# A change to a kernel

A Trainium2 kernel in raw Bass. Each change is traced through the code before it is run; then its result is given, and at the end why.

## The inputs

From the reference program:

~~~python
D_MODEL = 1024
BATCH = 1
SEQ = 1024
DEPTH = 1
GRID_W = 64
CTX_LEN = 256
CHUNK = 128
GMLP_HEADS = 4
GMLP_W = D_MODEL // 2
GMLP_DH = GMLP_W // GMLP_HEADS
MLSTM_HEADS = 4
MLSTM_W = D_MODEL // 2
MLSTM_DH = MLSTM_W // MLSTM_HEADS
D_MIX = GMLP_W + MLSTM_W
CONV_W = 3
N_EXPERTS = 16
EC_FACTOR = 2
D_EXPERT = 2 * D_MODEL
EPS = 1e-6
U_COL = 0
VG_COL = GMLP_W
Q_COL = 2 * GMLP_W
O_COL = Q_COL + MLSTM_W
K_COL = O_COL + MLSTM_W
PROJ_W = K_COL + 2 * MLSTM_W + 4 * MLSTM_HEADS
kernel_name = 'hybrid_gmlp_mlstm_expert_choice_dit_block'
_drawn_inputs = setup_inputs
def setup_inputs(seed: int = 0) -> dict:
    key = jax.random.key(seed)
    ks = jax.random.split(key, 22)
    nrm = lambda k, shape, s: jax.random.normal(k, shape, jnp.float32) * s
    f_bias = jnp.linspace(3.0, 6.0, MLSTM_HEADS, dtype=jnp.float32)
    return {
        'x': nrm(ks[0], (BATCH, SEQ, D_MODEL), 1.0),
        'c': nrm(ks[1], (BATCH, D_MODEL), 1.0),
        'ctx': nrm(ks[2], (BATCH, CTX_LEN, D_MODEL), 1.0),
        'c_ctx': nrm(ks[3], (D_MODEL,), 1.0),
        'w_mod': nrm(ks[4], (DEPTH, D_MODEL, 6 * D_MODEL), 0.5 * D_MODEL ** -0.5),
        'b_mod': nrm(ks[5], (DEPTH, 6 * D_MODEL), 0.02),
        'norm_mix_g': 1.0 + nrm(ks[6], (DEPTH, D_MODEL), 0.02),
        'w_in': nrm(ks[7], (DEPTH, D_MODEL, PROJ_W), D_MODEL ** -0.5),
        'conv_q': nrm(ks[8], (DEPTH, CONV_W, MLSTM_W), CONV_W ** -0.5),
        'conv_k': nrm(ks[9], (DEPTH, CONV_W, MLSTM_W), CONV_W ** -0.5),
        'b_igate': nrm(ks[10], (DEPTH, 2, MLSTM_HEADS), 0.1),
        'b_fgate': f_bias + nrm(ks[11], (DEPTH, 2, MLSTM_HEADS), 0.1),
        'gmlp_ws': nrm(ks[12], (DEPTH, GMLP_HEADS, CHUNK, CHUNK), CHUNK ** -0.5),
        'gmlp_bs': 1.0 + nrm(ks[13], (DEPTH, GMLP_HEADS, CHUNK), 0.02),
        'mlstm_norm_g': 1.0 + nrm(ks[14], (DEPTH, MLSTM_W), 0.02),
        'w_out': nrm(ks[15], (DEPTH, D_MIX, D_MODEL), D_MIX ** -0.5),
        'norm_ffn_g': 1.0 + nrm(ks[16], (DEPTH, D_MODEL), 0.02),
        'w_router': nrm(ks[17], (DEPTH, D_MODEL, N_EXPERTS), D_MODEL ** -0.5),
        'w_gate_e': nrm(ks[18], (DEPTH, N_EXPERTS, D_MODEL, D_EXPERT), D_MODEL ** -0.5),
        'w_up_e': nrm(ks[19], (DEPTH, N_EXPERTS, D_MODEL, D_EXPERT), D_MODEL ** -0.5),
        'w_down_e': nrm(ks[20], (DEPTH, N_EXPERTS, D_EXPERT, D_MODEL), D_EXPERT ** -0.5),
        'final_g': 1.0 + nrm(ks[21], (D_MODEL,), 0.02),
    }
def setup_inputs(seed=0):
    import zlib
    import numpy as np
    out = dict(_drawn_inputs(seed))
    spreads = {}
    factors = {'ctx': 16.374,
     'norm_mix_g': 7.75,
     'b_igate': 64.0,
     'gmlp_bs': 8.0,
     'mlstm_norm_g': 8.0,
     'norm_ffn_g': 8.0,
     'final_g': 7.372}
    for name, (base, spread) in spreads.items():
        noise = np.random.default_rng([zlib.crc32(name.encode()), seed]).standard_normal(out[name].shape)
        drawn = base * np.exp(spread * noise) if base else spread * noise
        out[name] = jnp.asarray(drawn.astype(out[name].dtype))
    for name, factor in factors.items():
        out[name] = (out[name] * factor).astype(out[name].dtype)
    return out
~~~

## The kernel

This version passes the check below. Parts that the changes do not touch are left out, as marked.

~~~python
import math
import concourse.bass as bass
from contextlib import ExitStack
from concourse import mybir
ALU = mybir.AluOpType
ACT = mybir.ActivationFunctionType
AX = mybir.AxisListType
F32 = mybir.dt.float32
F32R = mybir.dt.float32r
BF16 = mybir.dt.bfloat16
U32 = mybir.dt.uint32
P = 128
# ... lines 13 to 15 left out
def hybrid_block(nc, x, c, ctx, c_ctx, w_mod, b_mod, norm_mix_g, w_in, conv_q, conv_k, b_igate, b_fgate,
                 gmlp_ws, gmlp_bs, mlstm_norm_g, w_out, norm_ffn_g, w_router, w_gate_e, w_up_e,
                 w_down_e, final_g, out, ffn_in, stream, modrows):
    D = x.shape[2]
    T = x.shape[1]
    TC = ctx.shape[1]
    KT = D // P
    NT = T // P
    NTC = TC // P
    NE = w_router.shape[2]
    CAP = 2 * T // NE
    H = gmlp_ws.shape[1]
    W = H * P
    DE = w_gate_e.shape[3]
    ROWS = 32 + H
    TA = TC + T
    V1 = P + 1
    R64 = 2 * H * NT
    LOG_INV_SCALE = 0.5 * math.log(P)
    assert CAP == P and W == 512 and D == 1024 and H == 4 and R64 == 64 and NTC == 2
    xf = x[0]
    cf = ctx[0]
    win = w_in[0].rearrange("(k p) n -> p k n", p=P)
    wmod = w_mod[0].rearrange("(k p) n -> p k n", p=P)
    wout = w_out[0].rearrange("(k p) n -> p k n", p=P)
    Q0, O0, K0 = 2 * W, 3 * W, 4 * W
    V0, G0 = K0 + W, K0 + 2 * W
    MOD_A = 2 * D // W
    MOD_B = 6 * D // W - MOD_A
    MOD_ORDER = [0, 2, 1, 3]
    MBQ = KT // 2
    HW = W // 2
    HP = [K0, K0 + HW, V0, V0 + HW, W, W + HW, 0, HW, Q0, Q0 + HW, O0, O0 + HW]
    HALF = 512
    NH2 = T // HALF
    GROUPS = [("g", h, 0, 0) for h in range(NH2)] + [("k", ct, h, 0) for ct in range(2) for h in range(NH2)]
    WAVE = len(GROUPS)
    GROUPS += [("gc", 0, 0, 0)] + [("kc", ct, 0, 0) for ct in range(2)]
    GROUPS += [("k", ct, h, 1) for ct in (2, 3) for h in range(NH2)] + [("kc", ct, 0, 1) for ct in (2, 3)]
    for hf in range(2):
        GROUPS += [("vc", n, hf, 2 + hf) for n in range(NTC)] + [("v", n, hf, 2 + hf) for n in range(NT)]
    for hf in range(2):
        GROUPS += [("vg", n, hf, 4 + hf) for n in range(NT)]
    for kind, first in (("u", 6), ("q", 8), ("o", 10)):
        GROUPS += [(kind, ct, h, first + ct // 2) for ct in range(H) for h in range(NH2)]
    GAT = {g[0:3]: n for n, g in enumerate(GROUPS)}
    HP_FIRST = [min(n for n, g in enumerate(GROUPS) if g[3] == i) for i in range(len(HP))]
    HP_LAST = [max(n for n, g in enumerate(GROUPS) if g[3] == i) for i in range(len(HP))]
    def pbank(g):
        return g if g < WAVE else (g - WAVE) % 4
    XS = 8
    XR = 4
    MSLOT = 2
    ESLOT = 4
    GUC = DE // W
# ... lines 71 to 77 stand in the diff
        BASE = 16512
        KB = 1024
        SMALL, G2R, RA, HT, YG, KTR, VTR, QVR, YMR, TAIL, TOP = (
            0, 2816, 6912, 39680, 105216, 121600, 137984, 158624, 175008, 191392, 212856)
        HS, SR, KN, WK = HT, HT + 16 * KB, HT + 32 * KB, HT + 48 * KB
        def at(off, name, shape, dt=F32):
            return nc.alloc_sbuf_tensor_at(name, shape, dt, offset=BASE + off)
        def region(a, b):
            top = [a]
            def take(name, shape, dt=F32):
                off = top[0]
                size = math.prod(shape[1:]) * (2 if dt == BF16 else 4)
                top[0] = off + (size + 31) // 32 * 32
                assert top[0] <= b, (name, top[0], b)
                return at(off, name, shape, dt)
            return take
        def sem(name):
            return es.enter_context(nc.semaphore(name))
        sm = region(SMALL, G2R)
        ident = sm("ident", [P, P])
        ones = sm("ones", [P, P])
        vcol = sm("vcol", [P, P])
        scol = sm("scol", [P, KT, 2])
        mod = sm("mod", [P, 2 * KT, 2])
        amix = sm("amix", [P, KT, 2])
        stat = sm("stat", [P, 4, 16])
        idx_f = sm("idx_f", [P, NE])
        idx_u = sm("idx_u", [P, NE], U32)
        gatec = sm("gatec", [P, NE])
        epsc = sm("epsc", [P, 1])
        floorc = sm("floorc", [P, 1])
        identb = sm("identb", [P, P], BF16)
        gbias = sm("gbias", [P, 1])
        g2row = at(G2R, "g2row", [P, D])
        vecs = at(G2R, "vecs", [P, P])
        wsraw = at(G2R + 512, "wsraw", [P, H, P])
        wsT = at(G2R, "wsT", [P, H, P])
        bsb = at(G2R + 2 * KB, "bsb", [P, H, P])
        bdm = at(G2R, "bdm", [P, H, P], F32R)
        bdf = at(G2R + 2 * KB, "bdf", [P, H, P], F32R)
        hpr = [at(RA + i * 16 * KB, f"hpr{i}", [P, KT, HW]) for i in range(2)]
        hpl = [at(RA + i * 16 * KB, f"hpl{i}", [P, KT, HW], F32R) for i in range(2)]
        hph = [at(RA + i * 16 * KB + 8 * KB, f"hph{i}", [P, KT, HW], F32R) for i in range(2)]
        ring = at(RA, "ring", [P, MSLOT, KT, W])
        hTr = at(HT, "hTr", [P, KT, T])
        hTl = at(HT, "hTl", [P, KT, T], F32R)
        hTh = at(HT + 32 * KB, "hTh", [P, KT, T], F32R)
        hcr = at(YG, "hcr", [P, KT, TC])
        hcl = at(YG, "hcl", [P, KT, TC], F32R)
        hch = at(YG + 8 * KB, "hch", [P, KT, TC], F32R)
        moda = [at(o, f"moda{n}", [P, KT, W]) for n, o in enumerate((HT + 32 * KB, HT + 48 * KB, KTR, QVR))]
        wgr = at(VTR, "wgr", [P, KT, P])
        wgl = at(VTR, "wgl", [P, KT, P], F32R)
        wgh = at(VTR + 4 * KB, "wgh", [P, KT, P], F32R)
        mrow = at(VTR + 8 * KB, "mrow", [2, MOD_A, W])
        xs = [at(o + i % 4 * 4 * KB, f"xs{i}", [P, D]) for i, o in enumerate([YMR] * 4 + [RA + 16 * KB] * 4)]
# ... lines 134 to 140 left out
        ygTh = at(RA + 16 * KB, "ygTh", [P, H, T], F32R)
        ymTl = at(YMR, "ymTl", [P, H, T], F32R)
        ymTh = [at(VTR + ((NTC + n) * H * V1 * 4 + 31) // 32 * 32, f"ymTh{n}", [P, H, P], F32R) for n in range(NT)]
        wor = [at(o, f"wor{n}", [P, KT, W]) for n, o in enumerate((RA, KTR))]
        wol = [at(o, f"wol{n}", [P, KT, W], F32R) for n, o in enumerate((RA, KTR))]
        woh = [at(o, f"woh{n}", [P, KT, W], F32R) for n, o in enumerate((KN, SR))]
        mbw = at(YMR, "mbw", [P, 3, 2, W])
        macc = at(YMR + 12 * KB, "macc", [P, 2, W])
# ... lines 149 to 163 left out
        tl = region(TAIL, TOP)
# ... lines 165 to 167 left out
        knc = at(TAIL, "knc", [P, NTC, H, P])
        vwc = at(TAIL + 4 * KB, "vwc", [P, NTC, H, V1])
        sel = at(TAIL, "sel", [P, 2 * NT, P], F32R)
# ... lines 171 to 204 left out
        x2 = [at(o, f"x2_{i}", [P, D]) for i, o in enumerate((QVR + 12 * KB, VTR))]
        h2 = at(WK, "h2", [P, 2, D])
        h2T = at(WK + 8 * KB, "h2T", [P, 2, KT, P])
        oq = region(QVR, YMR)
        grow = oq("grow", [P, D])
        a2row = oq("a2row", [P, D])
        b2row = oq("b2row", [P, D])
        ffng = at(WK + 12 * KB, "ffng", [P, D])
        ot = region(TAIL, TOP)
        wr = ot("wr", [P, KT, NE])
        aff = ot("aff", [P, NT // 2, 2, 32])
        eaff = ot("eaff", [P, NT, NE])
        lgT = ot("lgT", [NE, NT, P])
# ... lines 218 to 223 left out
        topm = ot("topm", [P, NE])
        xe = at(HS, "xe", [P, D])
        xeh = at(HS + 4 * KB, "xeh", [P, KT, P], F32R)
        xel = at(HS + 8 * KB, "xel", [P, KT, P], F32R)
        yw = at(HS + 12 * KB, "yw", [P, D])
        wh = at(YG, "wh", [P, 4, KT * W // 2], F32R)
        wlv = [at(o, f"wl{i}", [P, KT * W // 2], F32R)[:] for i, o in enumerate((VTR, VTR + 8 * KB, YMR, YMR + 8 * KB))]
        hidh = at(WK, "hidh", [P, DE // P, P], F32R)
        hidl = at(WK + 8 * KB, "hidl", [P, DE // P, P], F32R)
        ring2 = at(SR, "ring2", [P, ESLOT - MSLOT, KT, W])
# ... lines 234 to 236 left out
        fgrow = eq("fgrow", [P, D])
        tok = eq("tok", [P, D])
        ev = region(VTR + 16 * KB, QVR)
# ... lines 240 to 266 left out
        gains_in = sem("gains_in")
# ... lines 268 to 334 left out
        x2_out = [sem(f"x2_out{i}") for i in range(2)]
        h2_out = [sem(f"h2_out{i}") for i in range(2)]
        h2_t = sem("h2_t")
        h2_c = sem("h2_c")
        rt_done = sem("rt_done")
        lg_c = sem("lg_c")
        lg_t = sem("lg_t")
        ex_arg = sem("ex_arg")
        ex_done = sem("ex_done")
        aff_ready = sem("aff_ready")
        aff_t = sem("aff_t")
        top_ready = sem("top_ready")
        top_t = sem("top_t")
        idx_ready = sem("idx_ready")
        e_in = [sem(f"e_in{i}") for i in range(ESLOT)]
        hi_done = sem("hi_done")
        lo_done = sem("lo_done")
        mm_done = sem("mm_done")
        idxg_ready = sem("idxg_ready")
        xe_in = sem("xe_in")
        xe_t = sem("xe_t")
        xeh_done = sem("xeh_done")
        xel_done = sem("xel_done")
        sil_done = sem("sil_done")
        hid_done = sem("hid_done")
        hid_t = sem("hid_t")
        hidh_done = sem("hidh_done")
        hidl_done = sem("hidl_done")
        yw_done = sem("yw_done")
        added = sem("added")
        gate_ready = sem("gate_ready")
        fin_in = [sem(f"fin_in{i}") for i in range(NT)]
        froot_ready = sem("froot_ready")
        fin_ready = sem("fin_ready")
        out_in = sem("out_in")
        tok_sum = sem("tok_sum")
        tok_sq = sem("tok_sq")
        tok_root = sem("tok_root")
        tok_ready = sem("tok_ready")
        tok_out = sem("tok_out")
        def chain(eng, s):
            n = [0]
            def link(ins):
                n[0] += 1
                ins.then_inc(s, 1)
                eng.wait_ge(s, n[0])
            return link
# ... lines 382 to 388 stand in the diff
            n = KT * W // 2
            return v[:, m % 2 * n:(m % 2 + 1) * n]
        VROW = {}
        row = 0
        for name, n in (("b_mod", 6 * KT), ("c", KT), ("c_ctx", KT), ("mix_g", KT),
                        ("conv_q", 3 * H), ("conv_k", 3 * H), ("mlstm_g", H)):
            VROW[name] = row
            row += n
        NVEC = row
        HEAD_PE = "r0 t0 t1 t2 t3 t4 c0 r1 t5 t6 c1 t7 t8 t9 r2".split()
        HEAD_ACT = "t0 t1 t2 t3 e0 e1 t4 e2 t5 e3 e4 t6 t7 g t8 t9 e5 e6 e7 e8 e9 w".split()
        HEAD_DVE = "t0 t1 t2 t3 r0 e0 e1 t4 e2 e3 c0 t5 e4 t6 t7 g t8 t9 r1 e5 e6 c1 e7 e8 e9".split()
        STEPS = [(j, d) for j in range(NT) for d in range(2)]
        NS = len(STEPS)
        NSU = NS - 2
        def chunk(s):
            j, d = STEPS[s]
            return j if d == 0 else NT - 1 - j
        ORDER = [chunk(s) for s in range(NT, NS)]
        WO_TURN = [(0, 0), (0, 2), (1, 0), (1, 2), (0, 4), (0, 6), (1, 4), (1, 6)]
        ROOTS = [[slice(2, 6)], [slice(0, 2), slice(6, 8)]]
        assert sorted(ORDER[0:4]) == [2, 3, 4, 5]
        def obank(t):
            return 6 if t == 0 else 2 * (t % 2)
        def hbank(n):
            return 4 + n % 2 if n < 4 else 6
        def col(kind, d, c0):
            a = "UWE".index(kind) * R64 + 32 * d + c0
            return cols[:, a:a + 8 * (H - 1) + 1:8]
        def ctx_col(d, n):
            a = 3 * R64 + n * ROWS + 32 * d
            return cols[:, a:a + H]
        def num_view(b):
            return ps[:, 4 + b, 0:2 * V1].rearrange("p (a v) -> p a v", v=V1)
        XS_TURNS = [len(range(i, NTC + NT, XS)) for i in range(XS)]
        def tbank(t):
            return 2 * (t % 3)
        block = es.enter_context(nc.Block())
        @block.gpsimd
        def _(pool):
            link = chain(pool, pool_step)
            def head_consts():
                link(pool.memset(ident[:], 0.0))
                link(pool.affine_select(out=ident[:], in_=ident[:], compare_op=ALU.not_equal, fill=1.0, base=0,
                                        pattern=[[-1, P]], channel_multiplier=1))
                pool.memset(ones[:], 1.0)
                pool.memset(epsc[:], EPS)
# ... lines 436 to 463 left out
                                          base=0, pattern=[[0, H], [sign, P]], channel_multiplier=-sign)
            link(last)
            pool.sem_inc(consts_in, 1)
            pool.wait_ge(xt_ready, NTC + NT)
            pool.wait_ge(mod_in[MOD_A - 1], 16)
            def mod_load(q):
                i, k = q // MBQ, 2 * (q % MBQ)
                if q >= 3:
                    pool.wait_ge(mb_done, q - 2)
                pool.dma_start(mbw[:, q % 3], wmod[:, k:k + 2, (MOD_A + i) * W:(MOD_A + i + 1) * W])\
                    .then_inc(x_in[q % 3], 16)
            for q in range(3):
                mod_load(q)
            pool.wait_ge(ws_t, 1)
            pool.dma_start(bsb[:], gmlp_bs[0].partition_broadcast(P)).then_inc(bs_in, 16)
            pool.wait_ge(pj_done, GAT["gc", 0, 0] + 1)
            pool.memset(vt[:, :, :, P:V1], 1.0).then_inc(consts_in, 1)
            for q in range(3, MOD_B * MBQ):
                mod_load(q)
            pool.wait_ge(modb_done, MOD_B - 1)
            pool.dma_start(macc[0:MOD_B, 0, :], b_mod[0, MOD_A * W:(MOD_A + MOD_B) * W].rearrange("(i n) -> i n", n=W))\
                .then_inc(bs_in, 16)
            pool.wait_ge(modb_ready, 1)
            pool.dma_start(modrows.rearrange("a (i n) -> (a i) n", n=W), macc[0:MOD_B, 0, :]).then_inc(modrows_out, 16)
            pool.wait_ge(cols_ready, 1)
            pool.wait_ge(pj_free, GAT["v", NT - 1, 1] + 1)
            for s in range(NSU):
                d, c0 = STEPS[s][1], chunk(s)
                if s >= 2:
                    pool.wait_ge(su_done, s - 1)
                else:
                    pool.wait_ge(pj_done, len(GROUPS))
                w = col("W", d, c0).unsqueeze(2).to_broadcast([P, H, V1])
                pool.tensor_tensor(vw[:, s % 2], vt[:, NTC + c0], w, ALU.mult).then_inc(vw_done, 1)
            pool.wait_ge(su_done, NSU)
            pool.wait_ge(f_done, NS)
            pool.wait_ge(qs_done, NS)
            pool.dma_start(wr[:], w_router[0].rearrange("(k p) n -> p k n", p=P)).then_inc(op_in, 16)
            for dst, src, s in ((grow, modrows[:, 0:D], op_in), (b2row, modrows[:, D:2 * D], op_in),
                                (a2row, modrows[:, 2 * D:3 * D], op_in), (ffng, norm_ffn_g, op_in),
                                (g2row, modrows[:, 3 * D:4 * D], gains_in)):
                pool.dma_start(dst[:], src[0].partition_broadcast(P)).then_inc(s, 16)
            for t in range(NT):
                if t >= 2:
                    pool.wait_ge(x2_out[t % 2], 16 * (t // 2))
                    pool.wait_ge(h2_ready, t - 1)
# ... lines 510 to 516 stand in the diff
            def gather(e):
                pool.sem_inc(pool_turn, 1)
                pool.indirect_dma_start(
                    out=xe[:, :], out_offset=None, in_=ffn_in,
                    in_offset=bass.IndirectOffsetOnAxis(ap=idx_e[:, 0:1], axis=0)).then_inc(xe_in, 16)
            def scatter(e):
                pool.wait_ge(yw_done, e + 1)
                pool.sem_inc(pool_turn, 1)
                pool.indirect_dma_start(
                    out=stream, out_offset=bass.IndirectOffsetOnAxis(ap=idx_e[:, 1:2], axis=0),
# ... lines 527 to 532 stand in the diff
            with pool.Fori(1, NE - 1) as e:
                scatter(e - 1)
                pool.wait_ge(idxg_ready, e + 2)
                pool.wait_ge(xe_t, 2 * e + 2)
                gather(e + 1)
                pool.wait_ge(added, 16 * e)
            scatter(NE - 2)
            pool.wait_ge(added, 16 * (NE - 1))
# ... lines 541 to 546 stand in the diff
                out=out[0], out_offset=bass.IndirectOffsetOnAxis(ap=idx_u[:, NE - 1:NE], axis=0),
                in_=yw[:, :], in_offset=None).then_inc(tok_out, 16)
            pool.wait_ge(tok_out, 16)
        @block.sync
        def _(sp):
            def half_piece(i):
                if i >= 2:
                    sp.wait_ge(pj_done, HP_LAST[i - 2] + 1)
                sp.dma_start(hpr[i % 2][:], win[:, :, HP[i]:HP[i] + HW]).then_inc(hp_in[i % 2], 16)
            def mod_piece(n):
                a = MOD_ORDER[n] * W
                sp.dma_start(moda[n][:], wmod[:, :, a:a + W]).then_inc(mod_in[n], 16)
            a = MOD_ORDER[0] * W
            sp.dma_start(moda[0][:, 0:KT // 2], wmod[:, 0:KT // 2, a:a + W]).then_inc(mod_in[0], 16)
            sp.wait_ge(mod_in[0], 32)
            mod_piece(1)
            half_piece(0)
            mod_piece(2)
            mod_piece(3)
            sp.wait_ge(xt_ready, XS)
            half_piece(1)
            sp.wait_ge(pj_free, NH2)
            for n, t in enumerate((gi, gf)):
                for d in range(2):
                    r = n * 2 * H + d * H
                    sp.dma_start(ffn_in[r:r + H, :], t[32 * d:32 * d + H, TC:TA]).then_inc(gst_out, 16)
            sp.wait_ge(gst_out, 64)
            for n, t in enumerate((rI, rF)):
                src = ffn_in[n * 2 * H:(n + 1) * 2 * H, :].rearrange("r (c t) -> (r c) t", t=P)
                sp.dma_start(t[:], src).then_inc(gl_in, 16)
            for i in range(2, len(HP)):
                half_piece(i)
            sp.wait_ge(pj_done, HP_LAST[len(HP) - 2] + 1)
            sp.dma_start(wor[0][:], wout[:, :, 0:W]).then_inc(hp_in[0], 16)
            sp.wait_ge(kt_t, NT)
            sp.dma_start(wor[1][:], wout[:, :, W:2 * W]).then_inc(hp_in[1], 16)
            def eslot(m):
                return ring[:, m] if m < MSLOT else ring2[:, m - MSLOT]
            def load(e, m):
                if m < 2 * GUC:
                    w, c0 = (w_gate_e, w_up_e)[m % 2], m // 2 * W
                    src = w[0][e, :, c0:c0 + W].rearrange("(k p) n -> p k n", p=P)
                    dst = eslot(m % ESLOT)
                else:
                    r0 = (m - 2 * GUC) * DK * P
                    src = w_down_e[0][e, r0:r0 + DK * P, :].rearrange("(k p) n -> p k n", p=P)
                    dst = eslot(m % ESLOT).rearrange("p k n -> p (k n)").rearrange("p (k n) -> p k n", k=DK)
                sp.dma_start(dst, src).then_inc(e_in[m % ESLOT], 16)
            for m in range(EC):
                if m < ESLOT:
                    sp.wait_ge(op_done, NT)
                else:
                    sp.wait_ge(lo_done, 2 * (m - ESLOT + 1))
                load(0, m)
            with sp.Fori(1, NE) as e:
# ... lines 602 to 614 stand in the diff
            link = chain(act, act_step)
            rows = {"b_mod": b_mod[0], "c": c[0], "c_ctx": c_ctx, "mix_g": norm_mix_g[0],
                    "conv_q": conv_q[0].rearrange("j n -> (j n)"), "conv_k": conv_k[0].rearrange("j n -> (j n)"),
                    "mlstm_g": mlstm_norm_g[0]}
            for name, v in rows.items():
                n = v.shape[0] // P
                act.dma_start(vecs[VROW[name]:VROW[name] + n, :], v.rearrange("(r p) -> r p", p=P)).then_inc(vecs_in, 16)
            a = MOD_ORDER[0] * W
            act.dma_start(moda[0][:, KT // 2:], wmod[:, KT // 2:, a:a + W]).then_inc(mod_in[0], 16)
            act.dma_start(wsraw[:], gmlp_ws[0].rearrange("h p q -> p h q")).then_inc(ws_in, 16)
            act.wait_ge(vcol_ready, 1)
            act.activation(scol[:].rearrange("p k c -> p c k"),
                           vcol[:, VROW["c"]:VROW["c"] + 2 * KT].rearrange("p (c k) -> p c k", c=2),
                           ACT.Silu).then_inc(scol_ready, 1)
            act.wait_ge(consts_in, 1)
            def token_square(t):
                act.wait_ge(x_in[t % XS], 16 * (t // XS + 1))
                if t >= 1:
                    act.wait_ge(ss_ready, t)
                link(act.activation(raw[:, 1:1 + D], xs[t % XS][:], ACT.Square, accum_out=stat[:, 0, t:t + 1]))
                act.activation(stat[:, 1, t:t + 1], stat[:, 0, t:t + 1], ACT.Sqrt, bias=epsc[:],
                               scale=1.0 / D).then_inc(ss_ready, 1)
            def norm_copy(t):
                act.wait_ge(xt_ready, t + 1)
                hk = KT // 2
                dst = hcr[:, 0:hk, t * P:(t + 1) * P] if t < NTC else hTr[:, 0:hk, (t - NTC) * P:(t - NTC + 1) * P]
                act.activation(dst, ps[:, tbank(t), :].rearrange("p (k t) -> p k t", k=hk), ACT.Copy).then_inc(xt_free_a, 1)
            def gates_high():
                act.wait_ge(gates_in, 8 * 16)
                act.activation(wgh[:], wgr[:], ACT.Copy).then_inc(hp_hi, 1)
            def piece_high(i):
                act.wait_ge(hp_in[i % 2], 16 * (i // 2 + 1))
                act.activation(hph[i % 2][:], hpr[i % 2][:], ACT.Copy).then_inc(hp_hi, 1)
            for what in HEAD_ACT:
                if what == "g":
                    gates_high()
                elif what == "w":
                    piece_high(0)
                else:
                    {"t": token_square, "e": norm_copy}[what[0]](int(what[1:]))
            for k in range(KT):
                act.wait_ge(h_mod, k + 1 if k < KT // 2 else k + 1 + KT // 2)
                act.activation(hTh[:, k], hTr[:, k], ACT.Copy).then_inc(h_hi, 1)
            act.wait_ge(h_mod, 2 * KT)
            act.activation(hch[:], hcr[:], ACT.Copy).then_inc(h_hi, 1)
            act.wait_ge(ws_t, 1)
            act.activation(wsT[:], ps[:, 6, :].rearrange("p (h q) -> p h q", h=H), ACT.Copy).then_inc(wsT_ready, 1)
# ... lines 662 to 848 left out
                act.wait_ge(h2_t, t + 1)
                if t >= 2:
                    act.wait_ge(rt_done, t - 1)
                act.activation(h2T[:, t % 2], two(4, 6).rearrange("p (k t) -> p k t", k=KT),
                               ACT.Copy).then_inc(h2_c, 1)
            def logit_copy(t):
                act.wait_ge(rt_done, t + 1)
                act.activation(lgT[:, ORDER[t], :], ps[0:NE, 7, 0:P], ACT.Copy).then_inc(lg_c, 1)
            for t in range(NT):
                act.wait_ge(x2_ready, t + 1)
                act.dma_start(stream[ORDER[t] * P:(ORDER[t] + 1) * P, :], x2[t % 2][:]).then_inc(x2_out[t % 2], 16)
                if t >= 1:
                    act.wait_ge(ss2_ready, t)
                link(act.activation(h2[:, t % 2], x2[t % 2][:], ACT.Square, accum_out=stat[:, 0, t:t + 1]))
                act.activation(stat[:, 1, t:t + 1], stat[:, 0, t:t + 1], ACT.Sqrt, bias=epsc[:],
                               scale=1.0 / D).then_inc(ss2_ready, 1)
                if t >= 1:
                    act.wait_ge(h2_ready, t)
                    act.dma_start(ffn_in[ORDER[t - 1] * P:(ORDER[t - 1] + 1) * P, :], h2[:, (t - 1) % 2, :]).then_inc(h2_out[(t - 1) % 2], 16)
                    feature_copy(t - 1)
                if t >= 2:
                    logit_copy(t - 2)
                if t + 5 < NT:
                    head_scale(t + 5)
                if t + 3 < NT:
                    gated_high(t + 3)
            act.wait_ge(h2_ready, NT)
            act.dma_start(ffn_in[ORDER[NT - 1] * P:(ORDER[NT - 1] + 1) * P, :], h2[:, (NT - 1) % 2, :]).then_inc(h2_out[(NT - 1) % 2], 16)
            logit_copy(NT - 2)
            feature_copy(NT - 1)
            logit_copy(NT - 1)
            act.wait_ge(ex_arg, 1)
            act.activation(eaff[:], eaff[:], ACT.Exp).then_inc(ex_done, 1)
            def features_high(e, r):
                act.wait_ge(xe_t, 2 * e + r + 1)
                hk = KT // 2
                act.activation(xeh[:, r * hk:(r + 1) * hk], ps[:, 7, :].rearrange("p (k t) -> p k t", k=hk),
                               ACT.Copy).then_inc(xeh_done, 1)
            def split_high(e, m, first):
                if m % 2 == 0:
                    pm = m // 2
                    act.wait_ge(e_in[pm % ESLOT], e * (16 * EC // ESLOT) + 16 * (pm // ESLOT + 1))
                if not first or m >= 4:
                    act.wait_ge(mm_done, e * (2 * EC) + m - 3)
                act.activation(whv[m % 4], eview(m), ACT.Copy).then_inc(hi_done, 1)
            def final_root(t):
# ... lines 895 to 909 stand in the diff
                        if not first or q >= 2:
                            act.wait_ge(hid_done, e * GUC + q - 1)
                        act.activation(sil[:, q % 2], ps[:, 2 * (q % 2), :], ACT.Silu).then_inc(sil_done, 1)
                    if m % 4 == 1 and 9 <= m < 4 * GUC + 6:
                        q = (m - 9) // 4
                        act.wait_ge(hid_t, e * GUC + q + 1)
                        act.activation(hidh[:, 4 * q:4 * q + 4], ps[:, 4, :].rearrange("p (k t) -> p k t", k=4),
                                       ACT.Copy).then_inc(hidh_done, 1)
                    if not last and m in (21, 23):
                        features_high(e + 1, (m - 21) // 2)
            for m in range(4):
                split_high(0, m, True)
            act.wait_ge(idx_ready, 1)
            features_high(0, 0)
            features_high(0, 1)
            expert(0, True, False)
            with act.Fori(1, NE - 1) as e:
                expert(e, False, False)
            expert(NE - 1, False, True)
            for t in range(EARLY, NT):
                final_root(t)
            for n in range(2):
                act.wait_ge(tok_sum, n + 1)
                act.activation(xe[:, n * W:(n + 1) * W], tok[:, n * W:(n + 1) * W], ACT.Square,
                               accum_out=lastst[:, 0, n:n + 1]).then_inc(tok_sq, 1)
            act.wait_ge(tok_sq, 3)
            act.activation(lastst[:, 2, 0:1], lastst[:, 1, 0:1], ACT.Sqrt, bias=epsc[:],
                           scale=1.0 / D).then_inc(tok_root, 1)
        @block.tensor
        def _(pe):
            def mm(o, l, r, start, stop):
                return pe.matmul(o, l, r, start=start, stop=stop)
            def mm3(o, lh, ll, rh, rl, start, stop):
                mm(o, ll, rh, start, False)
                mm(o, lh, rl, False, False)
                return mm(o, lh, rh, False, stop)
            pe.wait_ge(consts_in, 1)
            pe.wait_ge(vecs_in, 16 * 7)
            pe.transpose(ps[:, 4, 0:NVEC], vecs[0:NVEC, :], ident[0:NVEC, 0:NVEC]).then_inc(vec_t, 1)
            def token_tile(t):
                pe.wait_ge(xn_ready, t + 1)
                if t >= 3:
                    pe.wait_ge(xt_free_a, t - 2)
                    pe.wait_ge(xt_free_v, t - 2)
                for k in range(KT):
                    last = pe.transpose(ps[:, tbank(t) + k // 4, k % 4 * P:(k % 4 + 1) * P],
# ... lines 956 to 1175 left out
            def weights_low(n, k):
                pe.wait_ge(wo_lo, WO_TURN.index((n, k // 2 * 2)) + 1)
# ... lines 1178 to 1224 left out
            def route(t):
# ... lines 1226 to 1230 left out
                for k in range(KT):
                    last = mm(ps[0:NE, 7, 0:P], wr[:, k, :], h2T[:, t % 2, k], k == 0, k == KT - 1)
# ... lines 1233 to 1241 left out
            for n in range(NT):
                last = pe.transpose(ps[:, 6, n * NE:(n + 1) * NE], lgT[:, n, :], ident[0:NE, 0:NE])
# ... lines 1244 to 1252 left out
            def features(e, r):
# ... lines 1254 to 1259 left out
                for k in range(hk):
                    last = pe.transpose(ps[:, 7, k * P:(k + 1) * P], xe[:, (r * hk + k) * P:(r * hk + k + 1) * P],
                                        ident[:])
                last.then_inc(xe_t, 1)
            def expert(e, first, last_one):
                pe.wait_ge(xel_done, 2 * e + 2)
                for m in range(2 * EC):
                    pe.wait_ge(hi_done, e * (2 * EC) + m + 1)
                    pm, hf = m // 2, m % 2
                    if pm < 2 * GUC:
# ... lines 1270 to 1279 left out
                        pe.wait_ge(lo_done, e * (2 * EC) + m + 1)
# ... lines 1281 to 1283 left out
                    else:
# ... lines 1285 to 1289 left out
                        for kk in range(hk):
                            for n in range(2):
                                w = whv[m % 4][:, kk * D + n * W:kk * D + (n + 1) * W]
                                mm(ps[:, 5 + n, :], hidh[:, k0 + kk], w, k0 + kk == 0, False)
                                mm(ps[:, 5 + n, :], hidl[:, k0 + kk], w, False, False)
                        pe.wait_ge(lo_done, e * (2 * EC) + m + 1)
                        for kk in range(hk):
                            for n in range(2):
                                last = mm(ps[:, 5 + n, :], hidh[:, k0 + kk],
                                          wlv[m % 4][:, kk * D + n * W:kk * D + (n + 1) * W],
# ... lines 1300 to 1309 left out
                    if not last_one and m in (17, 19):
# ... lines 1311 to 1314 left out
            with pe.Fori(1, NE - 1) as e:
                expert(e, False, False)
            expert(NE - 1, False, True)
        @block.vector
        def _(dve):
# ... lines 1320 to 1322 left out
            def token_norm(t):
                dve.wait_ge(ss_ready, t + 1)
                link(dve.reciprocal(stat[:, 2, t:t + 1], stat[:, 1, t:t + 1]))
                dve.tensor_scalar(xs[t % XS][:], xs[t % XS][:], stat[:, 2, t:t + 1], None,
# ... lines 1327 to 1696 left out
            def normed(t):
                dve.wait_ge(ss2_ready, t + 1)
                link(dve.reciprocal(stat[:, 2, t:t + 1], stat[:, 1, t:t + 1]))
                link(dve.scalar_tensor_tensor(out=h2[:, t % 2], in0=x2[t % 2][:], scalar=stat[:, 2, t:t + 1],
# ... lines 1701 to 1722 left out
            lg = ps[:, 6, 0:NT * NE].rearrange("p (n e) -> p n e", n=NT)
            link(dve.memset(aff[:], 0.0))
            link(dve.tensor_reduce(srt[:, 0, :], lg, AX.X, ALU.max))
            dve.tensor_tensor(eaff[:], lg, srt[:, 0, :].unsqueeze(2).to_broadcast([P, NT, NE]),
# ... lines 1727 to 1730 left out
            for q in range(2):
                n = slice(q * NT // 2, (q + 1) * NT // 2)
                last = dve.tensor_tensor(aff[:, :, q, 0:NE], eaff[:, n],
                                         srt[:, 1, n].unsqueeze(2).to_broadcast([P, NT // 2, NE]), ALU.mult)
# ... lines 1735 to 1752 left out
            ia, ib, va, vb = (topc[:, i, q, 0:NE] for i in range(2) for q in range(2))
            dve.tensor_tensor(gatec[:], va, vb, ALU.max)
            dve.tensor_tensor(topm[:], va, vb, ALU.is_ge)
            link(dve.tensor_tensor(idx_f[:], ia, ib, ALU.subtract))
            link(dve.tensor_tensor(idx_f[:], idx_f[:], topm[:], ALU.mult))
            link(dve.tensor_tensor(idx_u[:], idx_f[:], ib, ALU.add))
            dve.nop().then_inc(idx_ready, 1)
            def gather_index(e):
                dve.tensor_copy(idx_e[:, 0:1], idx_u[:, bass.ds(e, 1)]).then_inc(idxg_ready, 1)
            def features_low(e, r):
                hk = KT // 2
                dve.wait_ge(xeh_done, 2 * e + r + 1)
                dve.tensor_tensor(xel[:, r * hk:(r + 1) * hk], ps[:, 7, :].rearrange("p (k t) -> p k t", k=hk),
                                  xeh[:, r * hk:(r + 1) * hk].bitcast(F32), ALU.subtract).then_inc(xel_done, 1)
            def weighted(e, loop):
                if loop:
                    dve.wait_ge(added, 16 * (e + 0))
                dve.tensor_copy(idx_e[:, 1:2], idx_u[:, bass.ds(e, 1)])
                link2(dve.tensor_copy(gate_e[:, 0:1], gatec[:, bass.ds(e, 1)]), e)
                dve.wait_ge(mm_done, e * (2 * EC) + 2 * EC)
                dve.scalar_tensor_tensor(out=yw[:], in0=two(5, 7), scalar=gate_e[:, 0:1], in1=g2row[:],
                                         op0=ALU.mult, op1=ALU.mult).then_inc(yw_done, 1)
            def link2(ins, e):
                ins.then_inc(gate_ready, 1)
                dve.wait_ge(gate_ready, e + 1)
            def split_low(e, m):
                dve.wait_ge(hi_done, e * (2 * EC) + m + 1)
                dve.tensor_tensor(wlv[m % 4], eview(m), whv[m % 4].bitcast(F32), ALU.subtract).then_inc(lo_done, 1)
            def expert(e, first, last_one, second=False):
                for m in range(2 * EC):
                    if not first or m >= 2:
                        split_low(e, m)
                    if m == 3 and not first:
                        weighted(e - 1, not second)
                    if m == 5 and not last_one:
                        dve.wait_ge(xe_in, e * 16 + 16)
                        gather_index(e + 1)
                    if m % 4 == 3 and 7 <= m < 4 * GUC + 4:
                        q = (m - 7) // 4
                        dve.wait_ge(sil_done, e * GUC + q + 1)
                        if not first or q >= 2:
                            dve.wait_ge(hid_t, e * GUC + q - 1)
                        dve.tensor_tensor(hid[:, q % 2], ps[:, 2 * (q % 2) + 1, :], sil[:, q % 2],
                                          ALU.mult).then_inc(hid_done, 1)
                    if m % 4 == 1 and 9 <= m < 4 * GUC + 6:
                        q = (m - 9) // 4
                        dve.wait_ge(hidh_done, e * GUC + q + 1)
                        dve.tensor_tensor(hidl[:, 4 * q:4 * q + 4], ps[:, 4, :].rearrange("p (k t) -> p k t", k=4),
# ... lines 1801 to 1814 stand in the diff
            for i in range(2):
                dve.wait_ge(x2_out[i], 16 * (NT // 2))
                dve.wait_ge(h2_out[i], 16 * (NT // 2))
            for m in range(2):
                split_low(0, m)
            features_low(0, 0)
            features_low(0, 1)
            expert(0, True, False)
            expert(1, False, False, True)
# ... lines 1824 to 1831 stand in the diff
                last = dve.scalar_tensor_tensor(out=yw[:, n * W:(n + 1) * W], in0=ps[:, 5 + n, :],
                                                scalar=gatec[:, NE - 1:NE], in1=g2row[:, n * W:(n + 1) * W],
                                                op0=ALU.mult, op1=ALU.mult)
            link(last)
            dve.wait_ge(xe_in, 16 * (NE + 1))
# ... lines 1837 to 1842 stand in the diff
            link(dve.reciprocal(lastst[:, 2, 1:2], lastst[:, 2, 0:1]))
            for n in range(2):
                dve.scalar_tensor_tensor(out=yw[:, n * W:(n + 1) * W], in0=tok[:, n * W:(n + 1) * W],
                                         scalar=lastst[:, 2, 1:2], in1=fgrow[:, n * W:(n + 1) * W],
                                         op0=ALU.mult, op1=ALU.mult).then_inc(tok_ready, 1)
_INS = ['x', 'c', 'ctx', 'c_ctx', 'w_mod', 'b_mod', 'norm_mix_g', 'w_in', 'conv_q', 'conv_k', 'b_igate', 'b_fgate',
        'gmlp_ws', 'gmlp_bs', 'mlstm_norm_g', 'w_out', 'norm_ffn_g', 'w_router', 'w_gate_e', 'w_up_e', 'w_down_e',
        'final_g']
def kernel(**inputs):
    import numpy as np
    from concourse import bacc
    from concourse.bass_utils import run_bass_kernel_spmd
    nc = bacc.Bacc("TRN2", target_bir_lowering=False, num_devices=1)
    arrays, args = {}, []
    for name in _INS:
        a = np.ascontiguousarray(inputs[name])
        arrays[f"in_{name}"] = a
        args.append(nc.dram_tensor(f"in_{name}", a.shape, mybir.dt.from_np(a.dtype), kind="ExternalInput").ap())
    shape = inputs["x"].shape
    out = nc.dram_tensor("out_0", shape, F32, kind="ExternalOutput").ap()
    ffn_in = nc.dram_tensor("ffn_in", shape[1:], F32, kind="Internal").ap()
    stream = nc.dram_tensor("stream", shape[1:], F32, kind="Internal").ap()
    modrows = nc.dram_tensor("modrows", (1, 4 * shape[2]), F32, kind="Internal").ap()
    hybrid_block(nc, *args, out, ffn_in, stream, modrows)
    r = run_bass_kernel_spmd(nc, [arrays], core_ids=[0])
    return r.results[0]["out_0"]
~~~

## The check

Each version is built for the chip and then run in the instruction-level simulator with its race detector on. The run must end, and the outputs must be finite and agree with the reference within bounds. A version can fail by a data race, a semaphore race, a deadlock, NaN or inf, wrong values, a read of memory that it has not written, or a refusal by the build. The simulator fills memory that was never written with NaN and refuses most reads of bytes that still belong to an earlier tile.

## Change 1, to the kernel above

~~~diff
--- before.py
+++ after.py
@@ -71,7 +71,9 @@
     DK = KT * W // D
     DC = DE // P // DK
     EC = 2 * GUC + DC
-    EARLY = 3
+    FT = 5
+    EARLY = 7
+    FIN_AT = [11 + 2 * t for t in range(EARLY)]
     assert EC % ESLOT == 0 and MOD_A == 4 and MOD_B == 8 and WAVE == 6
     es = ExitStack()
     with es:
@@ -382,7 +384,7 @@
         def two(a, b):
             return ps[:, a:b, :].rearrange("p b n -> p (b n)")
         whv = [wh[:, i, :] for i in range(4)]
-        finv = ring[:, :, :, :].rearrange("p s k n -> p (s k n)").rearrange("p (t d) -> p t d", t=NT)
+        fin = [at(TAIL + t * 4 * KB if t < FT else RA + (t - FT) * 4 * KB, f"fin{t}", [P, D]) for t in range(NT)]
         def eview(m):
             i = m // 2 % ESLOT
             v = (ring[:, i] if i < MSLOT else ring2[:, i - MSLOT]).rearrange("p k n -> p (k n)")
@@ -510,7 +512,6 @@
                 pool.dma_start(x2[t % 2][:], xf[ORDER[t] * P:(ORDER[t] + 1) * P, :]).then_inc(x_in[XR + t % 2], 16)
             pool.wait_ge(gains_in, 16)
             pool.wait_ge(idx_ready, 1)
-            pool.dma_start(fgrow[:], final_g.partition_broadcast(P)).then_inc(gains_in, 16)
             for i in range(2):
                 pool.wait_ge(h2_out[i], 16 * (NT // 2))
                 pool.wait_ge(x2_out[i], 16 * (NT // 2))
@@ -527,6 +528,7 @@
                     in_=yw[:, :], in_offset=None, compute_op=ALU.add).then_inc(added, 16)
             pool.wait_ge(idxg_ready, 1)
             gather(0)
+            pool.dma_start(fgrow[:], final_g.partition_broadcast(P)).then_inc(gains_in, 16)
             pool.wait_ge(idxg_ready, 2)
             pool.wait_ge(xe_t, 2)
             gather(1)
@@ -541,6 +543,10 @@
             pool.indirect_dma_start(
                 out=tok[:, :], out_offset=None, in_=stream,
                 in_offset=bass.IndirectOffsetOnAxis(ap=idx_u[:, NE - 1:NE], axis=0)).then_inc(xe_in, 16)
+            for t in range(NT):
+                if t == FT:
+                    pool.wait_ge(lo_done, 2 * EC * (NE - 1) + 2 * (EC - MSLOT - 1))
+                pool.dma_start(fin[t][:], stream[t * P:(t + 1) * P, :]).then_inc(fin_in[t], 16)
             pool.wait_ge(out_in, 16 * NT)
             pool.wait_ge(tok_ready, 2)
             pool.indirect_dma_start(
@@ -602,13 +608,9 @@
                 for m in range(EC):
                     sp.wait_ge(lo_done, e * (2 * EC) + 2 * (m - ESLOT + 1))
                     load(e, m)
-            sp.wait_ge(lo_done, 2 * EC * (NE - 1) + 2 * (EC - 2))
-            sp.wait_ge(added, 16 * (NE - 1))
-            for t in range(NT):
-                sp.dma_start(finv[:, t, :], stream[t * P:(t + 1) * P, :]).then_inc(fin_in[t], 16)
             for t in range(NT):
                 sp.wait_ge(fin_ready, t + 1)
-                sp.dma_start(out[0][t * P:(t + 1) * P, :], finv[:, t, :]).then_inc(out_in, 16)
+                sp.dma_start(out[0][t * P:(t + 1) * P, :], fin[t][:]).then_inc(out_in, 16)
             sp.wait_ge(out_in, 16 * NT)
         @block.scalar
         def _(act):
@@ -895,15 +897,15 @@
                 act.wait_ge(fin_in[t], 16)
                 if t >= 1:
                     act.wait_ge(froot_ready, t)
-                link(act.activation(xe[:], finv[:, t, :], ACT.Square, accum_out=stat[:, 0, t:t + 1]))
+                link(act.activation(xe[:], fin[t][:], ACT.Square, accum_out=stat[:, 0, t:t + 1]))
                 act.activation(stat[:, 1, t:t + 1], stat[:, 0, t:t + 1], ACT.Sqrt, bias=epsc[:],
                                scale=1.0 / D).then_inc(froot_ready, 1)
             def expert(e, first, last):
                 for m in range(2 * EC):
                     if not first or m >= 4:
                         split_high(e, m, first)
-                    if last and m >= 2 * EC - EARLY:
-                        final_root(m - 2 * EC + EARLY)
+                    if last and m in FIN_AT:
+                        final_root(FIN_AT.index(m))
                     if m % 4 == 3 and 7 <= m < 4 * GUC + 4:
                         q = (m - 7) // 4
                         act.wait_ge(mm_done, e * (2 * EC) + 4 * q + 4)
@@ -1801,14 +1803,14 @@
                                           hidh[:, 4 * q:4 * q + 4].bitcast(F32), ALU.subtract).then_inc(hidl_done, 1)
                     if not last_one and m in (21, 23):
                         features_low(e + 1, (m - 21) // 2)
-                    if last_one and m >= 2 * EC - EARLY:
-                        final_scale(m - 2 * EC + EARLY)
+                    if last_one and m in FIN_AT:
+                        final_scale(FIN_AT.index(m))
             def final_scale(t):
                 dve.wait_ge(froot_ready, t + 1)
                 link(dve.reciprocal(stat[:, 2, t:t + 1], stat[:, 1, t:t + 1]))
                 if t == 0:
                     dve.wait_ge(gains_in, 32)
-                dve.scalar_tensor_tensor(out=finv[:, t, :], in0=finv[:, t, :], scalar=stat[:, 2, t:t + 1],
+                dve.scalar_tensor_tensor(out=fin[t][:], in0=fin[t][:], scalar=stat[:, 2, t:t + 1],
                                          in1=fgrow[:], op0=ALU.mult, op1=ALU.mult).then_inc(fin_ready, 1)
             dve.wait_ge(idx_ready, 1)
             dve.tensor_copy(idx_e[:, 0:1], idx_u[:, 0:1]).then_inc(idxg_ready, 1)
@@ -1824,8 +1826,6 @@
             with dve.Fori(2, NE - 1) as e:
                 expert(e, False, False)
             expert(NE - 1, False, True)
-            for t in range(EARLY, NT):
-                final_scale(t)
             dve.wait_ge(added, 16 * (NE - 1))
             dve.wait_ge(mm_done, 2 * EC * NE)
             for n in range(2):
@@ -1837,6 +1837,8 @@
             for n in range(2):
                 dve.tensor_tensor(tok[:, n * W:(n + 1) * W], tok[:, n * W:(n + 1) * W],
                                   yw[:, n * W:(n + 1) * W], ALU.add).then_inc(tok_sum, 1)
+            for t in range(EARLY, NT):
+                final_scale(t)
             dve.wait_ge(tok_sq, 2)
             dve.tensor_tensor(lastst[:, 1, 0:1], lastst[:, 0, 0:1], lastst[:, 0, 1:2], ALU.add).then_inc(tok_sq, 1)
             dve.wait_ge(tok_root, 1)
~~~

### Trace

1. Hunks in order.
 - Constants: `EARLY` goes 3 to 7; `FT = 5`; `FIN_AT = [11, 13, 15, 17, 19, 21, 23]`.
 - `finv` (a view of `ring`) becomes eight `fin[t]` tensors: t = 0..4 at `TAIL`, t = 5..7 at `RA`.
 - Pool: the `fgrow` load moves from after `idx_ready` to after `gather(0)`.
 - Pool: eight stream loads are added after the `tok` gather, with a `lo_done` wait before t = 5.
 - SP: its two waits and its stream loads go; stores read `fin[t]`.
 - ACT and DVE: `final_root`/`final_scale` use `fin[t]` and run at the m in `FIN_AT`.
 - DVE: the trailing `final_scale` loop moves behind the `tok_sum` adds.

2. Space and names. One `fin` is 1024 * 4 = 4096 bytes. Five from `TAIL` end at 191392 + 20480 = 211872, below `TOP` = 212856. With `BASE` that is 228384, under 224 KiB = 229376. The other three take `RA`..`RA`+12288. A ring slot is 8 * 512 * 4 = 16384 bytes, so they lie wholly in slot 0. `at` is defined earlier in the same scope, and `FT` precedes its use. The names `fin0`..`fin7` clash with nothing printed; the semaphores are `fin_in…`.

3. Ring slot 0: is it free when t = 5 is loaded? GUC = 2048/512 = 4, DK = 4, DC = 4, EC = 12. The pool waits for 24 * 15 + 2 * (12 - 2 - 1) = 378. Each expert raises `lo_done` 24 times, and expert 0 has its m = 0, 1 issued before `expert(0, True, False)`. So 378 means halves m = 0..17 of expert 15 are split, pieces 0..8. Slot 0 holds pieces 0, 4 and 8, and piece 8 is m = 16, 17. ACT's reads come first through `dve.wait_ge(hi_done, ...)` in `split_low`. SP loads nothing after expert 15's twelve pieces, and its piece 8 load landed before ACT's `e_in` wait. Slots 1 to 3 are not touched. The new constant is exact.

4. `TAIL`: who still uses these bytes? `knc`, `vwc` and `sel` belong to the mixer phase. The `ot` region holds `wr`, `aff`, `eaff`, `lgT` and `topm`. Their printed consumers run before `dve.nop().then_inc(idx_ready, 1)`, or feed it through the PE transposes. The pool has passed `idx_ready`, then many `idxg_ready` and `yw_done` values produced by later DVE instructions, before the first `fin` load. Thus the last `topm` read, in the `idx_f` multiply, is long past.

5. Could an expert-phase tensor sit there? The printed ones do not: `xe`, `xeh`, `xel`, `yw` are at `HS`; `ring2` runs from `SR` to `WK`; `hidh`/`hidl` are at `WK`; `wh` runs from `YG` to `VTR`; `wlv` is at `VTR` and `YMR`; `ev` starts at `VTR` + 16 KB. The definition of `eq`, holding `fgrow` and `tok`, lies in left-out lines 234 to 236, so its base is unseen. A conflict with it is neither shown nor excluded. The name, beside `oq = region(QVR, YMR)`, suggests the 16 KiB at `QVR`, which nothing printed occupies in the expert phase.

6. `fgrow` moving later. Its sole shown reader waits `dve.wait_ge(gains_in, 32)` at t == 0. `gains_in` receives 16 for `g2row`, which the pool waits for, then 16 for `fgrow`; 32 needs both. The load is issued once before the loops and depends on nothing in expert 15, so m = 11 finds it without a cycle. A later write cannot collide with more of the routing phase than the earlier one did.

7. Stream ordering. The removed SP wait `added` >= 240 has a counterpart on the pool: `pool.wait_ge(added, 16 * (NE - 1))` before the tok gather. All 15 scatters have then landed. The first writes to `stream` from ACT are covered by the pool's `x2_out` waits. After that only reads of `stream` follow: the tok gather and eight loads. The Trainium skill's DMA page says order on a queue is not completion order and that the full semaphore count is what counts; each `fin_in[t]` has one DMA and a wait for 16, so no count can be filled by another DMA.

8. Deadlock in expert 15. DVE at m = 3 runs `weighted(14, ...)`, raising `yw_done` to 15; the pool scatters, sees `added` = 240, gathers `tok`, and loads `fin[0..4]`. At m = 11 ACT runs `final_root(0)`, needing only `fin_in[0]`; DVE then runs `final_scale(0)`. Middle: t = 3 at m = 17, still in `TAIL`. DVE issues `split_low(15, 17)` before `final_scale(3)`, so 378 is reached without `fin[5]`. t = 4 is at m = 19 and t = 5 at m = 21, after that. Last: t = 6 at m = 23.

9. Can ACT's stall hold the chain? ACT at m waits for `mm_done` of half m - 4, and `final_root` follows `split_high` of the same m. DVE's `split_low(17)` needs `hi_done` for m = 17, issued before `final_root(3)`. `final_root` waits only for its load, its own `froot_ready` and its own link. At m = 11 and 15, ACT runs the root before the SiLU, and DVE runs the product before the scale; the root depends on no later DVE work. No cycle appears.

10. The scratch `xe`. `final_root(0)` now writes it at m = 11. Expert 15's features were transposed out during expert 14; ACT saw both `xe_t` values in `features_high(15, 0)` and `features_high(15, 1)`. The pool's last gather into `xe` preceded those transposes. The later tok squares follow `final_root(7)` on ACT, whose link waits for its completion.

11. The tail. After its expert DVE forms `yw`, adds to `tok` giving `tok_sum` 1 and 2, then runs `final_scale(7)`, waiting for `froot_ready` 8. ACT runs `final_root(7)` before waiting for `tok_sum`, so neither holds the other. `tok_sq` goes 2, DVE's add 3, then ACT's root; unchanged. `fin_ready` still rises in t order, so SP stores `fin[t]` only after its scale. The pool's final scatter to `out` keeps `out_in` >= 128 and `tok_ready` >= 2.

12. Operands: the ACT square reads SBUF and writes SBUF `xe`; the DVE scale is in place on SBUF with `fgrow`, all from partition 0. Eight plain fp32 loads on the pool queue are legal. No PSUM bank is added.

13. Weighing: no fault found in the printed lines. The riskiest new access is the load of `fin[5]` into live ring slot 0, closed by `pool.wait_ge(lo_done, 2 * EC * (NE - 1) + 2 * (EC - MSLOT - 1))`. The residue is the unseen base of `eq`. The forecast is that the version passes.

Verdict before the run: it passes the check (chance of passing: 88 in 100).

### Result

The version passed the check. It also gave the right result on a Trainium2 chip.

## Why change 1 passed

A near version deadlocked:

~~~text
DeadlockException: Deadlock detected!
simulate(): machine quiescent with 9 timeline(s) still parked — deadlock:
  Core 0: ACT waits for SP, SP waits for DVE, DVE waits for ACT.
  The program has branches, so an instruction said to be still to come may never run.
  Core 0: ACT is stuck at I-1632 (Activation, kernel.py:901): fin_in0 (Sem238) is 0 and must be >= 16. SP I-618 (DMACopy, kernel.py:611) would add 16, but comes 7 instructions after I-7950, where SP is stuck.
[cut]
~~~

From that version to this one:

~~~diff
--- before.py
+++ after.py
@@ -544,4 +544,8 @@
                 out=tok[:, :], out_offset=None, in_=stream,
                 in_offset=bass.IndirectOffsetOnAxis(ap=idx_u[:, NE - 1:NE], axis=0)).then_inc(xe_in, 16)
+            for t in range(NT):
+                if t == FT:
+                    pool.wait_ge(lo_done, 2 * EC * (NE - 1) + 2 * (EC - MSLOT - 1))
+                pool.dma_start(fin[t][:], stream[t * P:(t + 1) * P, :]).then_inc(fin_in[t], 16)
             pool.wait_ge(out_in, 16 * NT)
             pool.wait_ge(tok_ready, 2)
@@ -605,9 +609,4 @@
                     sp.wait_ge(lo_done, e * (2 * EC) + 2 * (m - ESLOT + 1))
                     load(e, m)
-            sp.wait_ge(added, 16 * (NE - 1))
-            for t in range(NT):
-                if t == FT:
-                    sp.wait_ge(lo_done, 2 * EC * (NE - 1) + 2 * (EC - MSLOT - 1))
-                sp.dma_start(fin[t][:], stream[t * P:(t + 1) * P, :]).then_inc(fin_in[t], 16)
             for t in range(NT):
                 sp.wait_ge(fin_ready, t + 1)
~~~

The early finish could most easily have broken on who issues the `stream` loads. `final_root(0)` now runs at m = 11 of expert 15 and blocks ACT on `fin_in[0]`.

In the near version SP issued that load behind expert 15's twelve weight pieces. Piece 10 waits for `lo_done` 360 + 2 * 7 = 374 and piece 11 for 376. With ACT stopped at m = 11 after `split_high`, `hi_done` covers m = 0 to 11, so `lo_done` stops at 372. SP is therefore likely parked on the 374 wait (I-7950), DVE on ACT's signals, and ACT on `fin_in0` = 0. That is the printed ring ACT, SP, DVE.

The passing version issues the loads from the pool: `pool.dma_start(fin[t][:], stream[t * P:(t + 1) * P, :])`. Before them stands `pool.wait_ge(added, 16 * (NE - 1))`, which needs only the scatter released at DVE m = 3. It also keeps the stream reads behind all fifteen scatters.

The loads that reuse ring slot 0 wait for 378, reached when DVE splits m = 17. ACT first needs `fin_in[5]` at m = 21, so that wait closes no cycle.

The rule comes from the code and the message: a queue runs its waits in order, so a load cannot sit behind waits that its own consumer can release only after it has that load.

The trace in hindsight. Step 6 is false in one point: `final_scale` is not the sole shown reader of `fgrow`, since the last DVE scale also reads `in1=fgrow[:, n * W:(n + 1) * W]`; it comes later on the same queue than the wait for `gains_in` 32, so the conclusion stands. Step 9 names m = 11 and 15 but leaves out m = 19, where the same order of root, SiLU, product and scale holds. Steps 8 and 9 decided the case: the pool reaches `fin[0..4]` after the work of m = 3, and 378 is met at m = 17, before `final_root(5)` at m = 21. Recounted: 24 * 15 + 18 = 378, and `fin4` ends at 16512 + 211872 = 228384 of 229376 bytes. The trace did not say why SP could not issue these loads; the near run supplies that. Step 5 rested on the left-out placement of `eq`, and step 4 on an `ot` region partly left out. The simulator pass, with the race detector on, shows no conflict there in that run; the right result on the chip was reported separately.

To carry over. When a consumer is moved earlier in a software pipeline, list every wait ahead of its load on the issuing queue and check that each can be met while the consumer is blocked; check the same for the wait that frees the reused buffer.
